# A change to a kernel

A Trainium2 kernel in raw Bass. Each change is traced through the code before it is run; then its result is given, and at the end why.

## The inputs

From the reference program:

~~~python
D_MODEL = 2048
BATCH = 1
SEQ = 256
DEPTH = 1
ATTN_HEAD_DIM = 64
D_ATTN = D_MODEL // 2
N_ATTN_HEADS = D_ATTN // ATTN_HEAD_DIM
ROT_DIM = ATTN_HEAD_DIM // 4
ROPE_THETA = 500000.0
DILATED_PATTERNS = ((128, 1), (512, 4), (2048, 16))
ATTN_BLOCK = 128
SSM_HEAD_DIM = 64
D_SSM = D_MODEL // 2
N_SSM_HEADS = D_SSM // SSM_HEAD_DIM
SSM_GROUPS = 4
SSM_STATE = 128
CONV_WIDTH = 4
SSD_CHUNK = 128
D_CONV = D_SSM + 2 * SSM_GROUPS * SSM_STATE
DT_MIN = 1e-3
DT_MAX = 1e-1
D_MIX = D_ATTN + D_SSM
D_IN = 3 * D_ATTN + D_SSM + D_CONV + N_SSM_HEADS
N_MEM = 256
N_CROSS_HEADS = 4
CROSS_HEAD_DIM = 128
D_CROSS = N_CROSS_HEADS * CROSS_HEAD_DIM
D_FF = 4 * D_MODEL
EPS = 1e-6
PLE_DIM = 256
RMS_EPS = 1e-6
N_HEADS = 16
QK_NOPE_DIM = 128
QK_ROPE_DIM = 64
V_HEAD_DIM = 128
QK_HEAD_DIM = QK_NOPE_DIM + QK_ROPE_DIM
Q_LORA_RANK = 768
KV_LORA_RANK = 512
ROPE_THETA_2 = 10000.0
Q_BLOCK = 128
D_RNN = D_MODEL
RNN_BLOCKS = 16
RNN_BLOCK_DIM = D_RNN // RNN_BLOCKS
LRU_C = 8.0
def setup_inputs(seed=0):
    out = dict(first_inputs(seed))
    for name, value in second_inputs(seed + 1).items():
        if name != "x":
            out[name + "_2"] = value
    return out
def setup_inputs(seed=0):
    import zlib
    import numpy as np
    out = dict(_drawn_inputs(seed))
    spreads = {}
    factors = {'g_q': 4.307,
     'g_k': 3.848,
     'g_attn_out': 3.756,
     'conv_b': 3.072,
     'g_ssm_out': 4.007,
     'g_cross': 8.0,
     'g_mem': 8.0,
     'g_cq': 8.0,
     'g_ck': 8.0,
     'g_mlp': 2.855,
     'b_gate_2': 62.296,
     'q_norm_2': 8.0,
     'kv_norm_2': 5.996,
     'conv_b_2': 41.584,
     'b_rg_a_2': 200.0,
     'b_rg_x_2': 64.0,
     'ple_norm_2': 200.0,
     'w_rg_a_2': 64.0,
     'w_rg_x_2': 7.306,
     'lru_lambda_2': 60.336,
     'ffn_norm_2': 8.0,
     'w_peer_q_2': 4.476,
     'peer_subkeys_2': 4.473,
     'peer_u_2': 4.93,
     'peer_v_2': 4.438,
     'p_2': 6.385,
     'w_ple_gate_2': 8.0,
     'w_ple_proj_2': 6.396}
    for name, (base, spread) in spreads.items():
        noise = np.random.default_rng([zlib.crc32(name.encode()), seed]).standard_normal(out[name].shape)
        drawn = base * np.exp(spread * noise) if base else spread * noise
        out[name] = jnp.asarray(drawn.astype(out[name].dtype))
    for name, factor in factors.items():
        out[name] = (out[name] * factor).astype(out[name].dtype)
    return out
~~~

## The kernel

This version passes the check below. Parts that the changes do not touch are left out, as marked.

~~~python
from contextlib import ExitStack
import numpy as np
import concourse.bass as bass
from concourse import mybir
F32 = mybir.dt.float32
U32 = mybir.dt.uint32
I32 = mybir.dt.int32
R32 = mybir.dt.float32r
ALU = mybir.AluOpType
ACT = mybir.ActivationFunctionType
AXX = mybir.AxisListType.X
NEG = -1e30
EPS = 1e-6
T = 256
UNIT = 1024
# ... lines 16 to 22 stand in the diff
        ("b_gate", 32), ("conv_w2", 64), ("conv_b2", 16), ("b_a", 16), ("b_x", 16), ("lam", 16),
# ... lines 24 to 48 left out
        self.unit0, self.chunk0, self.done0 = unit0, chunk0, done0
# ... lines 50 to 54 left out
    def done(self, c):
        b, j = divmod(c, self.per)
        return self.after(self.unit0 + self.order.index((b, self.parts - 1)), j)
# ... lines 58 to 65 left out
def counted(items):
    at, out = 0, {}
    for name, n in items:
        out[name] = at
        at += n
    return out
SCORE = counted([("attn", 16), ("ssd", 20), ("ck", 5), ("cross", 4),
                 ("rglru", 16), ("kr", 1), ("mla", 24), ("score", 8)])
TURN = counted([("mem", 1), ("rx", 1), ("attn", 16), ("ssd", 16), ("cross", 4), ("mla", 16), ("rows", 8)])
TURN3 = counted([("qk", 8), ("acs", 2), ("bt", 1), ("xst", 4)])
OUTS = counted([("attn", 16), ("ssd", 16), ("cross", 4), ("mla", 16)])
SQ = counted([("mem", 2), ("attn", 2), ("ssm0", 1), ("ssm1", 1), ("ssm2", 1), ("ssm3", 1), ("q_norm", 2), ("kv_norm", 1), ("ple_norm", 8)])
PSQ = counted([("mem", 1), ("g_mix", 16), ("g_cross", 16), ("g_mlp", 16), ("attn_norm", 16), ("ffn_norm", 16), ("final", 16)])
ADDED = counted([(n, 1) for n in ("g_mix", "g_cross", "g_mlp", "attn_norm", "ffn_norm", "final")])
HSQ = counted([("ck", 1)])
NORM = counted([("mem", 1), ("g_mix", 1), ("attn", 1), ("ssm0", 1), ("ssm1", 1), ("ssm2", 1), ("ssm3", 1), ("g_cross", 1), ("g_mlp", 1), ("attn_norm", 1),
                ("q_norm", 1), ("kv_norm", 1), ("ffn_norm", 1), ("ple_norm", 1), ("final", 1)])
MLAS = [0] + [2 + 3 * (i - 1) for i in range(1, 8)]
# ... lines 84 to 90 stand in the diff
        self.e, self.own, self.n, self.met, self.last = e, own, 0, {}, None
    def wait_ge(self, sem, n):
        if n > self.met.get(id(sem), 0):
            self.met[id(sem)] = n
            self.e.wait_ge(sem, n)
    def prev(self):
        if self.last is not None:
            self.wait_ge(*self.last)
    def done(self, ins, sig=None):
        if sig is None:
            self.n += 1
            sig = (self.own, self.n)
        ins.then_inc(sig[0], 1)
        self.last = sig
# ... lines 105 to 126 left out
def build(nc, A, out):
    ctx = ExitStack()
    with ctx:
        def sb(name, shape, dt=F32):
            return ctx.enter_context(nc.sbuf_tensor(name, shape, dt))
        def sem(name):
            return ctx.enter_context(nc.semaphore(name))
        co, ncon = offsets(CONSTS)
        vo, nvec = offsets(VECS)
        L, NUNITS = stream()
# ... lines 137 to 141 left out
        HS = sb("HS", [128, 2, 16 * T], R32)
# ... lines 143 to 152 left out
        TMP = sb("TMP", [128, 2, 1024])
        RS = sb("RS", [128, 2, T])
        SM = sb("SM", [128, 512])
        GT = sb("GT", [128, T])
# ... lines 157 to 163 stand in the diff
        def bank(L, c):
            return PS[(L.chunk0 + c) % 3][:, :]
        def score_bank(k):
            return PS[4 + k % 2][:, :]
        def con(name):
            o, n = co[name]
            return CON[:, o:o + n]
        def vec(name, i=0, n=1):
            o = vo[name][0] + i
            return VEC[:, o:o + n]
# ... lines 174 to 182 left out
        mxa, mxs = [bigr(4096, 8), bigr(2048, 8)], [bigr(6144, 8), bigr(18432, 8)]
        memh = [bigr(0, 16), bigr(12288, 16)]
        cx, hid = [bigr(8192, 4), bigr(9216, 4)], [bigr(0, 32), bigr(8192, 32)]
        cqs = [HS[:, :, :].rearrange("p a b -> p (a b)")[:, o:o + 1536].rearrange("p (c t) -> p c t", t=T) for o in (2048, 3584)]
        ys, cks = [bigr(4096, 16), bigr(0, 16)], [bigr(9472, 4), bigr(8192, 4)]
# ... lines 188 to 191 left out
        QT, QK = chunks(0, 8), chunks(0, 16)
        VT = big(4096, 2048).rearrange("p (i d) -> p i d", i=2)
        Z, XBC = chunks(6144, 8), chunks(8192, 16)
# ... lines 195 to 199 left out
        SS, TURNS = CS1[:, 0, 64:80], CS1[:, 0, 96:112].rearrange("p (i d) -> p i d", i=2)
# ... lines 201 to 216 left out
        CKV, KR, C_Q = chunks(8192, 4), chunks(9216, 1), chunks(9472, 6)
# ... lines 218 to 241 left out
        def den(h):
            return SM[:, 256 + 8 * (h % 4):264 + 8 * (h % 4)]
# ... lines 244 to 266 left out
        s_con, s_vec, s_pos = sem("con_in"), sem("vec_in"), sem("positions_in")
        s_mem = [sem(f"mem{i}_in") for i in range(4)]
# ... lines 269 to 276 left out
        s_score, s_sfree = sem("score_filled"), [sem(f"score{i}_free") for i in range(2)]
# ... lines 278 to 288 stand in the diff
        s_zs, s_conv, s_silu = sem("z_silu"), sem("conv_done"), sem("xbc_silu")
        s_seg, s_segx, s_ssw, s_sst = sem("segments"), sem("segments_exp"), sem("ssd_weights"), sem("ssd_gated")
# ... lines 291 to 297 stand in the diff
        s_gelu, s_ym, s_gin, s_gate = sem("y_gelu"), sem("y_gated"), sem("gate_in"), sem("gate_sigmoid")
        s_yhi, s_ys = sem("y_high"), sem("y_cut")
        s_low, s_lowhi, s_lowcut = sem("low_scaled"), sem("low_high"), sem("low_cut")
# ... lines 301 to 304 left out
        s_vused, s_pused, s_diag, s_gates = sem("rows_used_by_vector"), sem("rows_used_by_tensor"), sem("diagonal"), sem("gates")
# ... lines 306 to 312 stand in the diff
        def rms_groups(nch):
# ... lines 314 to 331 left out
        def sync(e):
# ... lines 333 to 336 left out
            e.dma_start(CON[:, :], A["consts"]).then_inc(s_con, 16)
            for u in range(4, NUNITS):
                if u >= NRAW:
                    e.wait_ge(s_lo, u - NRAW + 1)
                e.dma_start(RAW[:, u % NRAW, 0:STREAM[u].shape[1]], STREAM[u]).then_inc(s_w[u % NRAW], 16)
# ... lines 342 to 346 left out
                if u == L["w2_low"].unit0 + 6:
# ... lines 348 to 351 left out
                    e.wait_ge(s_ofree, OUTS["attn"] + 16)
                    e.dma_start(con("mask"), A["mask2"]).then_inc(s_mask, 16)
# ... lines 354 to 356 left out
                if u == L["w2_pp"].unit0 + 6:
                    e.wait_ge(s_mm, L["w_pq"].end())
                    e.dma_start(PTF, A["pT"]).then_inc(s_p, 16)
            for i in range(4):
                if i < 3:
                    e.wait_ge(s_pout, i + 1)
                else:
                    e.wait_ge(s_gout, 1)
# ... lines 365 to 368 left out
        def gpsimd(e):
            g = Engine(e, s_g)
            def square_sums(name, m):
                for c in range(0, 16, m):
                    q = PSQ[name] + c // m + 1
                    sq = sq_slot(c, m)
                    g.wait_ge(s_psq, q)
                    for j in range(m):
                        sig = (s_padd, q) if j == m - 1 else None
                        g.prev()
                        if c + j == 0:
# ... lines 380 to 385 stand in the diff
                if i == 4:
                    g.wait_ge(s_psq, PSQ["mem"] + 1)
                g.prev()
                if i == 0:
                    g.done(e.tensor_tensor(NSUM[:, :], MEM[:, 0, :], MEM[:, 0, :], ALU.mult))
                elif i < 4:
                    g.done(e.tensor_tensor(RS[:, 0, :], MEM[:, i, :], MEM[:, i, :], ALU.mult))
                    g.prev()
                    g.done(e.tensor_tensor(NSUM[:, :], NSUM[:, :], RS[:, 0, :], ALU.add))
                else:
# ... lines 396 to 404 stand in the diff
                slot, count, before = place[q]
# ... lines 406 to 409 left out
                elif slot >= 4:
                    e.wait_ge(s_mm, L["w_pq" if slot == 4 else "w2_pp"].end())
# ... lines 412 to 420 stand in the diff
        def tensor(e):
# ... lines 422 to 470 left out
            def normed(name):
                def src(k):
                    pe.wait_ge(s_nlo, NORMED[name] + k + 1)
                    return hs[0][:, k, :], hs[1][:, k, :]
                return src
            def cut_by(x, sem, count):
                def src(k):
# ... lines 478 to 480 left out
            def ones(n, q, sq, m, first, last):
                if first:
                    pe.wait_ge(s_nfree, n)
# ... lines 484 to 486 left out
                p.then_inc(s_sq, 1)
            def norm_end(name):
                pe.wait_ge(s_padd, PSQ[name] + 16)
# ... lines 490 to 496 stand in the diff
                p.then_inc(s_turn, 1)
            def mem_sum():
                pe.wait_ge(s_con, 16)
                pe.wait_ge(s_padd, PSQ["mem"] + 1)
                mm(norm_bank[:, 0:T], con("ones"), NSUM[:, :], True, False)
                for j in range(2):
                    pe.wait_ge(s_square, SQ["mem"] + j + 1)
                    for k in range(4):
                        p = mm(norm_bank[:, 0:T], con("ones"), tmp(j)[:, k, :], False, j == 1 and k == 3)
                    p.then_inc(s_sq, 1)
# ... lines 507 to 519 stand in the diff
# ... lines 520 to 525 left out
            def prepared(G):
                for _ in range(4):
                    yield
                for a in range(2):
                    pe.wait_ge(s_qkr, G + 1)
                    if G + a == 0:
                        pe.wait_ge(s_nfree, NORM["g_mix"] + 1)
                    pe.wait_ge(s_free3, TURN3["qk"] + 2 * G + a)
# ... lines 534 to 539 left out
            def softmax_head(name, h, score, P, PT, causal, vl, lo, rows, ahead=2):
# ... lines 541 to 553 left out
                pe.wait_ge(s_ofree, OUTS[name] + h)
# ... lines 555 to 562 left out
            def attn(h):
                c, lo = h // 2, 64 * (h % 2)
                def score(b):
                    pe.wait_ge(s_free3, TURN3["qk"] + 2 * (h // 4) + 2)
# ... lines 567 to 597 left out
            def ssd_x(n):
# ... lines 599 to 601 left out
                pe.wait_ge(s_nfree, NORM["attn"] + 1)
# ... lines 603 to 605 left out
            def ssd_head(h):
                g, c, lo = h // 4, h // 2, 64 * (h % 2)
# ... lines 608 to 629 left out
                pe.wait_ge(s_ofree, OUTS["ssd"] + h)
# ... lines 631 to 644 left out
            def rms_steps(name, n, sizes, j0, nch):
                for j, m in enumerate(sizes):
                    yield
                    ones(NORM[name] + n, SQ[name] + j0 + j, tmp((j + (name == "kv_norm")) % 2), m, j == 0,
                         j == len(sizes) - 1)
                for _ in rms_groups(nch):
                    yield
# ... lines 652 to 658 left out
                yield from rms_steps("attn", 0, [4, 4], 0, 8)
# ... lines 660 to 717 left out
            def mixed(k):
                if k < 8:
                    pe.wait_ge(s_mxa, 1 if k == 0 else 2 if k < 4 else 3)
# ... lines 721 to 738 left out
            def cross(h):
# ... lines 740 to 750 left out
                pe.wait_ge(s_cqsq, h + 1)
# ... lines 752 to 754 left out
                p.then_inc(s_cqsum, 1)
# ... lines 756 to 765 left out
                pe.wait_ge(s_ofree, OUTS["cross"] + h)
# ... lines 767 to 803 left out
            def rope2(k, buf):
                score_free(k)
                mm(score_bank(k)[:, 0:T], con("rot2"), buf, True, True).then_inc(s_score, 1)
            def low_norms():
                yield from rms_steps("q_norm", 0, [4, 2], 0, 6)
                yield from rms_steps("kv_norm", 0, [4], 0, 4)
# ... lines 810 to 880 left out
            def value(q, n, k):
                i, slot, p = n // 8, place[q][0], turn[q]
                if (n, k) == (0, 0):
                    pe.wait_ge(s_sfree[0], SCORE["score"] // 2 + 4)
                    pe.wait_ge(s_sfree[1], SCORE["score"] // 2 + 4)
                    pe.wait_ge(s_tfree, TURN["rows"] + 8)
                    pe.wait_ge(s_ofree, OUTS["mla"] + 16)
                if (n, k) == (8, 0):
                    for c in (13, 14, 15):
                        bank_done(L["w2_pp"], c)
                    pe.wait_ge(s_nfree, NORM["ple_norm"])
# ... lines 892 to 904 left out
            def half_sum(i, j):
# ... lines 906 to 909 left out
                p.then_inc(s_sq, 1)
# ... lines 911 to 934 left out
        def scalar(e):
# ... lines 936 to 941 left out
            def act(o, i, f, sig=None, bias=0.0, scale=1.0, acc=None):
                s.prev()
                if acc is not None:
                    s.done(e.activation(o, i, f, bias=bias, scale=scale, accum_out=acc), sig)
                else:
                    s.done(e.activation(o, i, f, bias=bias, scale=scale), sig)
# ... lines 948 to 952 left out
            def high(u):
                if made[0] <= u < NUNITS:
                    made[0] = u + 1
                    n = STREAM[u].shape[1]
                    s.wait_ge(s_w[u % NRAW], 16 * (u // NRAW + 1))
                    if u >= NPAIR:
                        s.wait_ge(s_mm, unit_end[u - NPAIR])
                    copy(HL[:, u % NPAIR, 0, 0:n], RAW[:, u % NRAW, 0:n], (s_hi, u + 1))
# ... lines 961 to 977 left out
            def normed_high(name, gain, c, m=1, fresh=None):
                n = NORMED[name]
# ... lines 980 to 996 stand in the diff
                    normed_high(name, name, c)
                return evac
            def x_high(c):
                s.wait_ge(s_x[c // 4], 16)
                act(hs[0][:, c, :], X[:, c, :], ACT.Identity, (s_nhi, NORMED["g_mix"] + c + 1), scale=vec("g_mix", c))
# ... lines 1002 to 1013 stand in the diff
# ... lines 1014 to 1017 left out
            def head_rstd(src, nch, k, q, n, dst, rows):
                act(tmp(1), src[:, :, :], ACT.Square, (s_hsquare, q + 1))
# ... lines 1020 to 1032 stand in the diff
                for a in range(2):
                    t = TURN3["qk"] + 2 * G + a + 1
# ... lines 1035 to 1038 left out
            def softmax_head(name, h, P, PT, scale, masked, causal, o, lo, rows, ahead=2):
                k, n = SCORE[name] + (MLAH[h] if name == "mla" else h), HEAD[name] + h
                s.wait_ge(s_max, n + 1)
                for i in range(2):
                    d = den(h)
                    if masked:
                        act(P[:, i * T:i * T + T], P[:, i * T:i * T + T], ACT.Exp, (s_exp, EXP[name] + h + 1) if i else None,
                            bias=d[:, i:i + 1], acc=d[:, 2 + i:3 + i])
                    else:
                        if h >= 3:
                            s.wait_ge(s_turn, TURN[name] + h - 2)
                        act(P[:, i * T:i * T + T], score_bank(k)[:, i * T:i * T + T], ACT.Exp, sig_score(k) if i else None,
                            bias=d[:, i:i + 1], scale=scale, acc=d[:, 2 + i:3 + i])
# ... lines 1052 to 1055 left out
                if h:
                    s.wait_ge(s_out, OUTS[name] + h)
                copy(PT[:, 0:w], tr_bank[:, 0:w], (s_tfree, t + 1))
                yield
                s.wait_ge(s_out, OUTS[name] + h + 1)
                copy(o, out_bank[lo:lo + rows, 0:T], (s_ohi, h + 1) if name == "mla" else (s_ofree, OUTS[name] + h + 1))
                yield
            def attn(h):
                lo = 64 * (h % 2)
# ... lines 1065 to 1089 left out
            def ssd_head(h):
                k, t = SCORE["ssd"] + h + h // 4 + 1, TURN["ssd"] + h
                s.wait_ge(s_seg, h + 1)
                if h >= 3:
                    s.wait_ge(s_out, OUTS["ssd"] + h - 2)
# ... lines 1095 to 1099 left out
                if h:
                    s.wait_ge(s_out, OUTS["ssd"] + h)
# ... lines 1102 to 1104 left out
            def head_norm(name, src):
                k = SCORE[name]
                head_rstd(src, 4, k, HSQ[name], 128, SM[0:4, 0:T], 4)
# ... lines 1108 to 1120 stand in the diff
                    yield
            def ssm_norm(g):
                if g == 0:
                    s.wait_ge(s_mxa, 3)
# ... lines 1125 to 1137 stand in the diff
                while h < 16 or live:
                    if h < 16 and ready[0] > h // 4:
                        live.append(attn(h))
# ... lines 1141 to 1190 left out
            for j in range(2):
                if j:
                    s.wait_ge(s_padd, PSQ["mem"] + 1)
                act(tmp(j), MEM[:, 8 + 4 * j:12 + 4 * j, :], ACT.Square, (s_square, SQ["mem"] + j + 1))
            high(4)
# ... lines 1196 to 1203 stand in the diff
                act(XBC[:, c:c + m, :], XBC[:, c:c + m, :], ACT.Silu, (s_silu, n))
# ... lines 1205 to 1209 left out
            def evac_v(c):
                block, i = divmod(c, 2)
                s.wait_ge(s_mm, L["w_v"].done(c))
                s.wait_ge(s_tfree, TURN["rx"] + 1)
                act(VT[:, i, 256 * block:256 * block + 256], bank(L["w_v"], c)[:, 0:256], ACT.Identity, sig_bank(L["w_v"], c),
                    scale=SM[:, 289 + i:290 + i])
# ... lines 1216 to 1219 left out
            def evac_qk(c):
                block, i = divmod(c, 2)
                G, a = divmod(block, 2)
                s.wait_ge(s_mm, L["w_qk"].done(c))
                if G >= 2:
                    s.wait_ge(s_turn3, TURN3["qk"] + 2 * G - 2)
                act(TG[G % 2][:, 512 * i + 256 * a:512 * i + 256 * a + 256], bank(L["w_qk"], c)[:, 0:256], ACT.Identity,
                    sig_bank(L["w_qk"], c), scale=SM[:, 289 + i:290 + i])
            def evac_cv(c):
                block, i = divmod(c, 2)
                s.wait_ge(s_mm, L["w_cv"].done(c))
                s.wait_ge(s_tfree, TURN["mem"] + 1)
# ... lines 1232 to 1254 left out
                yield from head_norm("ck", CK)
# ... lines 1256 to 1262 stand in the diff
            def cross(h):
                k, n, t, d, P = SCORE["cross"] + h, HEAD["cross"] + h, TURN["cross"] + h, den(h), CP[h % 3]
                while cq[0] <= h:
# ... lines 1266 to 1273 stand in the diff
                    s.wait_ge(s_turn, t - 2)
                for i in range(2):
                    act(P[:, i * T:i * T + T], score_bank(k)[:, i * T:i * T + T], ACT.Exp, sig_score(k) if i else None,
                        bias=d[:, i:i + 1], scale=d[:, 6 + i:7 + i], acc=d[:, 2 + i:3 + i])
                yield
                s.wait_ge(s_turn, t + 1)
                if h:
                    s.wait_ge(s_out, OUTS["cross"] + h)
                copy(CPT, tr_bank, (s_tfree, t + 1))
                yield
                s.wait_ge(s_out, OUTS["cross"] + h + 1)
                copy(cx[0][:, h, :], out_bank[:, 0:T], (s_cxhi, h + 1))
                yield
            g_cr = pipeline(cross(h) for h in range(4))
# ... lines 1288 to 1294 stand in the diff
                def evac_up(c):
                    n, buf = 32 * half + c + 1, tmp(c % 2)
# ... lines 1297 to 1299 left out
                dense(up, evac_up)
# ... lines 1301 to 1307 stand in the diff
            def rglru():
# ... lines 1309 to 1359 left out
            s.wait_ge(s_mm, L["w2_ga"].end())
# ... lines 1361 to 1369 stand in the diff
            s.wait_ge(s_mm, L["w2_rnn_o"].end())
# ... lines 1371 to 1387 left out
            s.wait_ge(s_lowcut, 5)
# ... lines 1389 to 1399 left out
            dense(L["w2_ao"], evac_ao, g_ml)
# ... lines 1401 to 1407 stand in the diff
                for i in range(2):
# ... lines 1409 to 1434 left out
            s.wait_ge(s_mm, L["w_pq"].end())
# ... lines 1436 to 1441 left out
            def half_square(i, j):
                s.wait_ge(s_tbf, 4 * i + j + 1)
                if j >= 2:
                    s.wait_ge(s_sq, SQ["ple_norm"] + 4 * i + j - 1)
# ... lines 1446 to 1467 left out
            for j in range(4):
                if j == 2:
                    high(pg.unit0 + 2)
                half_square(1, j)
# ... lines 1472 to 1480 stand in the diff
                s.wait_ge(s_res, c + 1)
                squared("final", c)
# ... lines 1483 to 1490 stand in the diff
            made = [0]
# ... lines 1492 to 1496 left out
            def ts(o, i, s1, s2, op0, op1=None, sig=None):
                v.prev()
                if s2 is None:
                    v.done(e.tensor_scalar(o, i, s1, None, op0), sig)
                else:
                    v.done(e.tensor_scalar(o, i, s1, s2, op0, op1), sig)
# ... lines 1503 to 1511 left out
            def recip(o, i, sig=None):
                v.prev()
                v.done(e.reciprocal(o, i), sig)
            def total(o, i, op, negate=False, sig=None):
                v.prev()
                v.done(e.tensor_reduce(o, i, AXX, op, negate=negate), sig)
# ... lines 1518 to 1544 left out
            def normed_low(name, c):
                n = NORMED[name] + c + 1
# ... lines 1547 to 1559 stand in the diff
# ... lines 1560 to 1565 left out
            def columns(c0, t):
                v.wait_ge(s_turn, t + 1)
                copy(SM[:, c0:c0 + 2], tr_bank[:, 0:256:128], (s_tfree, t + 1))
            def first():
# ... lines 1570 to 1580 left out
                v.wait_ge(s_con, 16)
# ... lines 1582 to 1602 left out
            def head_rstd(k, dst, n):
                v.wait_ge(*sig_score(k))
                recip(dst, dst, (s_rb, n))
            def prepared(G):
# ... lines 1607 to 1616 stand in the diff
                    xi = x[:, 512 * i:512 * i + 512].rearrange("p (q h d) -> p q h d", q=2, h=4)
                    tt(xi, xi, vec("g_qk", 0, 128).rearrange("p (q d) -> p q d", q=2).unsqueeze(2).to_broadcast([128, 2, 4, 64]),
# ... lines 1619 to 1657 left out
            def attn(h):
# ... lines 1659 to 1697 left out
            def ssd_head(h):
                g, c, lo = h // 4, h // 2, 64 * (h % 2)
# ... lines 1700 to 1712 left out
                if h:
                    v.wait_ge(s_turn, TURN["ssd"] + h)
                ts(XW, XST[:, 0, h * 64:h * 64 + 64], E_[:, 127:128], DTT[:, 0, h:h + 1], ALU.mult, ALU.mult)
                if h >= 2:
                    v.wait_ge(s_out, OUTS["ssd"] + h - 1)
# ... lines 1718 to 1724 left out
                v.wait_ge(s_out, OUTS["ssd"] + h + 1)
# ... lines 1726 to 1729 left out
            def head_norm(name, src, n):
# ... lines 1731 to 1734 left out
                for c in range(4):
                    v.wait_ge(s_score, k + 2 + c)
# ... lines 1737 to 1747 stand in the diff
                        stt(buf[:, c, :], src[:, c0 + c, :], gain(c0 + c), RS[:, r, :], ALU.mult, ALU.mult,
                            (s_half, half + j + 1) if c == m - 1 else None)
                    v.wait_ge(s_halfhi, half + j + 1)
                    tt(lo[:, c0:c0 + m, :], buf[:, 0:m, :], hi[:, c0:c0 + m, :].bitcast(F32), ALU.subtract,
                       (sem, j0 + j + 1))
                    yield
            def ssm_norm(g):
                hi, lo = [x[:, 2 * g:2 * g + 2, :] for x in mxs]
                for c in (2 * g, 2 * g + 1):
                    v.wait_ge(s_zs, c // 2 + 1)
# ... lines 1758 to 1769 stand in the diff
# ... lines 1770 to 1822 left out
# ... lines 1823 to 1830 stand in the diff
                scaled(CX, L, n)
                ts(o, CX, w(3), b, ALU.mult, ALU.add)
# ... lines 1833 to 1871 left out
            def cross(h):
                k, n, d, P = SCORE["cross"] + h, HEAD["cross"] + h, den(h), CP[h % 3]
                while cq[0] <= h:
# ... lines 1875 to 1882 stand in the diff
                recip(d[:, 4:6], d[:, 2:4])
# ... lines 1884 to 1974 left out
            def rope2(k, buf, sig):
# ... lines 1976 to 1979 left out
# ... lines 1980 to 1987 stand in the diff
# ... lines 1988 to 2086 left out
            def value(q, n, k):
                i, h = divmod(n, 8)
                row, sig = arrived(q)
# ... lines 2090 to 2168 left out
            low(pg + 2)
# ... lines 2170 to 2185 stand in the diff
                tt(o, o, RS[:, 0, :].unsqueeze(1).to_broadcast([128, 4, T]), ALU.mult, (s_pout, i + 1))
def constants():
# ... lines 2188 to 2206 left out
    c["iota"] = np.broadcast_to(np.arange(16), (128, 16))
# ... lines 2208 to 2215 stand in the diff
    d = p[:, None, None] + 128 * np.arange(2)[None, :, None] - t[None, None, :]
# ... lines 2217 to 2220 left out
def kernel(**inp):
# ... lines 2222 to 2280 left out
    vec = {
# ... lines 2282 to 2303 left out
~~~

## The check

Each version is built for the chip and then run in the instruction-level simulator with its race detector on. The run must end, and the outputs must be finite and agree with the reference within bounds. A version can fail by a data race, a semaphore race, a deadlock, NaN or inf, wrong values, a read of memory that it has not written, or a refusal by the build. The simulator fills memory that was never written with NaN and refuses most reads of bytes that still belong to an earlier tile.

## Change 1, to the kernel above

~~~diff
--- before.py
+++ after.py
@@ -16,7 +16,7 @@
 NRAW = 5
 NPAIR = 4
 CONSTS = [("ident", 128), ("ones", 128), ("rot2", 128), ("triu", 128), ("sel1", 7), ("mask", 512),
-          ("iota", 16), ("invf", 8), ("eps", 1), ("eps128", 1), ("eps64", 1)]
+          ("iota", 16), ("invf", 8), ("eps", 1), ("minus_half", 1)]
 VECS = [("g_mix", 16), ("g_cross", 16), ("g_mem", 16), ("g_mlp", 16), ("attn_norm", 16), ("ffn_norm", 16),
         ("ple_norm", 16), ("final_norm", 16), ("g_qk", 128), ("g_attn", 8), ("g_ssm", 8),
         ("conv_w", 64), ("conv_b", 16), ("d_skip", 8), ("g_cq", 1), ("g_ck", 1), ("q_norm", 6), ("kv_norm", 4),
@@ -84,7 +84,8 @@
 MLAH = [1 + 3 * (h // 2) + 2 * (h % 2) - (h == 15) for h in range(16)]
 HEAD, EXP = {"attn": 0, "cross": 16, "mla": 20}, {"attn": 0, "mla": 16}
 HALF = counted([("attn", 3), ("ssm0", 2), ("ssm1", 2), ("ssm2", 2), ("ssm3", 2)])
-RXN = {"mem": 1, "g_mix": 2, "g_cross": 3, "g_mlp": 4, "attn_norm": 5, "ffn_norm": 6, "ple_norm": 7}
+ROOT = counted([("mem", 1), ("g_mix", 1), ("qk", 4), ("attn", 1), ("ssm0", 1), ("ssm1", 1), ("ssm2", 1), ("ssm3", 1), ("g_cross", 1),
+                ("cross", 4), ("g_mlp", 1), ("attn_norm", 1), ("q_norm", 1), ("kv_norm", 1), ("ffn_norm", 1), ("ple_norm", 1), ("final", 1)])
 NORMED = counted([(n, 16) for n in ("g_mix", "g_cross", "g_mlp", "attn_norm", "ffn_norm", "ple_norm")])
 class Engine:
     def __init__(self, e, own=None):
@@ -157,7 +158,6 @@
         KEEP = sb("KEEP", [128, 4, T])
         GA = sb("GA", [128, 2, 128])
         NSUM = sb("NSUM", [128, T])
-        WARM = sb("WARM", [128, 1])
         RX, CX = KEEP[:, 2, :], KEEP[:, 3, :]
         PS = [ctx.enter_context(nc.psum_tensor(f"ps{i}", [128, 512], F32)) for i in range(8)]
         norm_bank, tr_bank, out_bank = PS[3][:, :], PS[6][:, :], PS[7][:, :]
@@ -278,11 +278,11 @@
         s_turn, s_tfree = sem("turn_filled"), sem("turn_free")
         s_out, s_ofree = sem("out_filled"), sem("out_free")
         s_square, s_sq, s_nfree = sem("squares_ready"), sem("squares_summed"), sem("norm_free")
-        s_nhi, s_nlo, s_rx = sem("normed_high"), sem("normed_low"), sem("rstd_ready")
+        s_nhi, s_nlo, s_root = sem("normed_high"), sem("normed_low"), sem("roots_taken")
         s_rb = sem("head_rstd_ready")
         s_v, s_a = sem("vector_op"), sem("scalar_op")
         s_sin = sem("sin_ready")
-        s_gsq, s_gsum, s_grt, s_qkr = sem("qk_squares"), sem("qk_squares_summed"), sem("qk_roots"), sem("qk_roped")
+        s_gsq, s_gsum, s_qkr = sem("qk_squares"), sem("qk_means"), sem("qk_roped")
         s_turn3, s_free3 = sem("turn3_filled"), sem("turn3_free")
         s_max, s_exp, s_prob = sem("row_max"), sem("row_exp"), sem("probs_ready")
         s_acs = sem("decay_sums")
@@ -291,7 +291,7 @@
         s_memhi, s_memlo = sem("mem_high"), sem("mem_low")
         s_half, s_mxa, s_mxs = sem("rms_scaled"), sem("attn_cut"), sem("ssm_cut")
         s_cxhi = sem("cross_high")
-        s_cqsq, s_cqsum, s_crt = sem("cq_squares"), sem("cq_squares_summed"), sem("cq_roots")
+        s_cqsq, s_cqsum, s_cmean = sem("cq_squares"), sem("cq_squares_summed"), sem("cq_means")
         s_hsq, s_hhi, s_hid = sem("hidden_squared"), sem("hidden_high"), sem("hidden_cut")
         s_xr, s_rgm, s_rga, s_rgs, s_rgq, s_y = (sem("xr_conv"), sem("rg_mult"),
                                                        sem("rg_exp"), sem("rg_arg"), sem("rg_sqrt"), sem("rg_scanned"))
@@ -306,7 +306,7 @@
         s_acc, s_tb, s_tbf = sem("values_joined"), sem("values_turned"), sem("values_added")
         s_gexp, s_gact = sem("gates_exp"), sem("acts_gelu")
         s_phi, s_pin, s_sig, s_res = sem("p_high"), sem("p_cut"), sem("ple_sigmoid"), sem("ple_added")
-        s_pout, s_xg, s_rstd, s_gout = sem("out_ready"), sem("x_gained"), sem("final_rstd"), sem("out_by_gpsimd")
+        s_pout, s_xg, s_gout = sem("out_ready"), sem("x_gained"), sem("out_by_gpsimd")
         s_ang, s_lin, s_lexp, s_alog = sem("angles_ready"), sem("log1p_in"), sem("log1p_exp"), sem("a_log_exp")
         s_psq, s_padd, s_g, s_nsum = sem("squares_to_add"), sem("squares_added"), sem("gpsimd_op"), sem("norm_summed")
         s_halfhi, s_hsquare, s_hsum = sem("rms_high"), sem("head_squares"), sem("head_squares_summed")
@@ -380,6 +380,10 @@
                             g.done(e.tensor_copy(NSUM[:, :], sq[:, 0, :]), sig)
                         else:
                             g.done(e.tensor_tensor(NSUM[:, :], NSUM[:, :], sq[:, j, :], ALU.add), sig)
+            def root(x, name, n=0, sig=None):
+                g.wait_ge(*((s_nfree, NORM[name] + 1) if sig is None else sig))
+                g.prev()
+                g.done(e.tensor_tensor(x, x, con("minus_half").to_broadcast([128, x.shape[-1]]), ALU.pow), (s_root, ROOT[name] + n + 1))
             for i in range(8):
                 if i == 0:
                     g.wait_ge(s_mem[0], 16)
@@ -396,9 +400,26 @@
                     g.done(e.tensor_tensor(NSUM[:, :], NSUM[:, :], tmp(1)[:, i - 4, :], ALU.add),
                            (s_padd, PSQ["mem"] + 1) if i == 7 else None)
             g.wait_ge(s_sq, SQ["mem"] + 1)
+            g.wait_ge(s_con, 16)
+            root(KEEP[:, 0, :], "mem")
             square_sums("g_mix", 1)
-            for name in ("g_cross", "g_mlp", "attn_norm", "ffn_norm"):
+            root(RX, "g_mix")
+            for G in range(4):
+                root(SS, "qk", G, (s_gsum, G + 1))
+            root(RS[:, 1, :], "attn")
+            for i in range(4):
+                root(RS[:, i % 2, :], f"ssm{i}")
+            square_sums("g_cross", 1)
+            root(RX, "g_cross")
+            for h in range(4):
+                root(den(h)[:, 6:8], "cross", h, (s_cmean, h + 1))
+            for name in ("g_mlp", "attn_norm"):
                 square_sums(name, 1)
+                root(RX, name)
+            root(RS[:, 1, :], "q_norm")
+            root(RS[:, 0, :], "kv_norm")
+            square_sums("ffn_norm", 1)
+            root(RX, "ffn_norm")
             e.wait_ge(s_turn, TURN["rows"] + 8)
             for q, (table, n, k) in enumerate(gathers):
                 i, h = divmod(n, 8)
@@ -412,9 +433,11 @@
                 e.indirect_dma_start(out=ROWS[slot], out_offset=None, in_=A["peer_" + table],
                                      in_offset=bass.IndirectOffsetOnAxis(ap=EX[:, i, 16 * h + k:16 * h + k + 1], axis=0)
                                      ).then_inc(s_row[slot], 16)
+            root(RX, "ple_norm")
             square_sums("final", 1)
+            root(RS[:, 0, :], "final")
             g.wait_ge(s_xg, 16)
-            g.wait_ge(s_rstd, 1)
+            g.prev()
             e.tensor_tensor(OUT[:, 12:16, :], OUT[:, 12:16, :], RS[:, 0, :].unsqueeze(1).to_broadcast([128, 4, T]),
                             ALU.mult).then_inc(s_gout, 1)
         @block.tensor
@@ -490,7 +513,7 @@
                 pe.wait_ge(s_nfree, NORM[name])
                 mm(norm_bank[:, 0:T], con("ones"), NSUM[:, :], True, True).then_inc(s_nsum, 1)
             def columns(row, n, t):
-                pe.wait_ge(s_rx, n)
+                pe.wait_ge(s_root, n)
                 pe.wait_ge(s_tfree, t)
                 for i in range(2):
                     p = tr(tr_bank[:, i * 128:i * 128 + 128], row[:, i * 128:i * 128 + 128])
@@ -507,13 +530,13 @@
             def first():
                 for _ in range(9):
                     yield
-                columns(KEEP[:, 0, :], RXN["mem"], TURN["mem"])
+                columns(KEEP[:, 0, :], ROOT["mem"] + 1, TURN["mem"])
                 yield
                 yield
                 norm_end("g_mix")
                 yield
                 yield
-                columns(RX, RXN["g_mix"], TURN["rx"])
+                columns(RX, ROOT["g_mix"] + 1, TURN["rx"])
                 yield
                 yield
                 yield
@@ -980,17 +1003,6 @@
                 for j in range(c, c + m):
                     act(hn_of(name)[0][:, j, :], X[:, j, :], ACT.Identity, (s_nhi, n + j + 1), scale=vec(gain, j))
                 squared(name, c, m)
-            def rstd(name, n, groups, dst, div, sums=s_sq):
-                s.wait_ge(sums, groups)
-                act(dst, norm_bank[:, 0:T], ACT.Sqrt, (s_nfree, NORM[name] + n + 1), bias=con("eps"), scale=1.0 / div)
-            def warm():
-                act(WARM[:, :], con("ones")[:, 0:1], ACT.Sqrt)
-            def norm_end(name, L=None):
-                if L is not None:
-                    warm()
-                    high(L.unit0 + 3)
-                s.wait_ge(s_nlo, NORMED[name] + 16)
-                rstd(name, 0, ADDED[name] + 1, RX, 2048, s_nsum)
             def residual(name, L, war=None):
                 def evac(c):
                     bank_done(L, c)
@@ -1002,12 +1014,12 @@
             def first():
                 for _ in range(3):
                     yield
+                s.wait_ge(s_sq, SQ["mem"] + 2)
                 for c in range(8):
                     x_high(8 + c)
                     squared("g_mix", 2 * c)
                     squared("g_mix", 2 * c + 1)
                     yield
-                norm_end("g_mix")
                 yield
                 yield
                 yield
@@ -1020,13 +1032,9 @@
                 s.wait_ge(s_score, k + 1)
                 act(dst, score_bank(k)[0:rows, 0:T], ACT.Sqrt, sig_score(k), bias=con("eps")[0:rows, :], scale=1.0 / n)
             def prepared(G):
-                t = SS.rearrange("p (i a) -> p i a", i=2)
                 s.wait_ge(s_qkr, G)
                 act(TMP[:, 0, :], TG[G % 2], ACT.Square, (s_gsq, G + 1))
                 yield
-                s.wait_ge(s_gsum, G + 1)
-                act(t[:, :, 0:4], t[:, :, 0:4], ACT.Sqrt, bias=con("eps64"))
-                act(t[:, :, 4:8], t[:, :, 4:8], ACT.Sqrt, (s_grt, G + 1), bias=con("eps"), scale=1.0 / 64)
                 yield
                 yield
                 yield
@@ -1108,13 +1116,11 @@
                 yield
                 for c in range(4):
                     yield
-            def rms_steps(name, n, src, sizes, j0, r, div, half, halves, hi, sem, war, t0=0):
+            def rms_steps(name, src, sizes, j0, half, halves, hi, sem, t0=0):
                 q = SQ[name] + j0
                 for j, m in enumerate(sizes):
                     act(tmp((j + t0) % 2)[:, 0:m, :], src[:, 4 * j:4 * j + m, :], ACT.Square, (s_square, q + j + 1))
                     yield
-                s.wait_ge(*war)
-                rstd(name, n, q + len(sizes), RS[:, r, :], div)
                 for j, (c, m) in enumerate(rms_groups(hi.shape[1])):
                     s.wait_ge(s_half, half + j + 1)
                     copy(hi[:, c:c + m, :], tmp((j + halves) % 2)[:, 0:m, :], (sem, half + j + 1))
@@ -1125,13 +1131,12 @@
                 else:
                     s.wait_ge(s_mxs, 2 * g)
                 s.wait_ge(s_sst, 2 * g + 2)
-                yield from rms_steps(f"ssm{g}", 0, Z[:, 2 * g:2 * g + 2, :], [2], 0, g % 2, 256, HALF[f"ssm{g}"], 1,
-                                     mxs[0][:, 2 * g:2 * g + 2, :], s_halfhi, (s_qkr, 4))
+                yield from rms_steps(f"ssm{g}", Z[:, 2 * g:2 * g + 2, :], [2], 0, HALF[f"ssm{g}"], 1,
+                                     mxs[0][:, 2 * g:2 * g + 2, :], s_halfhi)
             def attn_norm():
                 while not attended[0]:
                     yield
-                yield from rms_steps("attn", 0, QT, [4, 4], 0, 1, 1024, HALF["attn"], 0, mxa[0], s_halfhi,
-                                     (s_ofree, OUTS["attn"] + 16))
+                yield from rms_steps("attn", QT, [4, 4], 0, HALF["attn"], 0, mxa[0], s_halfhi)
                 attended[1] = True
             def attn_heads():
                 live, h = [], 0
@@ -1196,8 +1201,6 @@
             high(5)
             for c in range(8):
                 x_high(c)
-            s.wait_ge(s_con, 16)
-            rstd("mem", 0, SQ["mem"] + 2, KEEP[:, 0, :], 2048)
             g_bg = mixers()
             def silu(c, m, made, n):
                 s.wait_ge(s_conv, made)
@@ -1256,7 +1259,6 @@
             g_end = ending()
             dense(L["w_out"], residual("g_cross", L["w_out"]), g_end)
             drain(g_end)
-            norm_end("g_cross", L["w_cq"])
             cq = [0]
             def evac_cq(c):
                 cq[0] = c + 1
@@ -1266,8 +1268,6 @@
                     yield
                 bank_done(L["w_cq"], h)
                 act(tmp(0)[:, h, :], CQ[:, h, :], ACT.Square, (s_cqsq, h + 1))
-                s.wait_ge(s_cqsum, h + 1)
-                act(d[:, 6:8], norm_bank[:, 2 * h:2 * h + 2], ACT.Sqrt, (s_crt, h + 1), bias=con("eps128"))
                 yield
                 s.wait_ge(s_max, n + 1)
                 if h >= 3:
@@ -1288,7 +1288,6 @@
             dense(L["w_cq"], evac_cq, g_cr)
             drain(g_cr)
             dense(L["w_co"], residual("g_mlp", L["w_co"]))
-            norm_end("g_mlp", L["w_up0"])
             s.wait_ge(s_mm, L["w_co"].end())
             for half in range(2):
                 up = L[f"w_up{half}"]
@@ -1301,7 +1300,7 @@
                 if half:
                     s.wait_ge(s_hid, 64)
                 dense(L[f"w_down{half}"], residual("attn_norm", L["w_down1"]) if half else None)
-            norm_end("attn_norm", L["w2_low"])
+            high(L["w2_low"].unit0 + 3)
             s.wait_ge(s_lin, 2)
             act(SM[:, 288:304], SM[:, 288:304], ACT.Exp, (s_lexp, 2))
             dense(L["w2_low"])
@@ -1361,9 +1360,9 @@
             def low_norms():
                 s.wait_ge(s_ys, 4)
                 s.wait_ge(s_y, 16)
-                yield from rms_steps("q_norm", 0, C_Q, [4, 2], 0, 1, 768, 11, 0, cqs[0], s_halfhi, (s_ys, 4))
+                yield from rms_steps("q_norm", C_Q, [4, 2], 0, 11, 0, cqs[0], s_halfhi)
                 s.wait_ge(s_lowcut, 3)
-                yield from rms_steps("kv_norm", 0, CKV, [4], 0, 0, 512, 14, 0, cks[0], s_halfhi, (s_ys, 4), 1)
+                yield from rms_steps("kv_norm", CKV, [4], 0, 14, 0, cks[0], s_halfhi, 1)
             g_low = low_norms()
             dense(L["w2_rnn_o"], None, g_low)
             drain(g_low)
@@ -1401,7 +1400,6 @@
             s.wait_ge(s_mm, L["w2_ao"].end())
             s.wait_ge(s_qp, 8)
             dense(L["w2_out"], residual("ffn_norm", L["w2_out"]))
-            norm_end("ffn_norm", L["w_pq"])
             def rows():
                 for _ in range(4):
                     yield
@@ -1472,9 +1470,6 @@
                 for c in range(4 * j, 4 * j + 4):
                     act(hg[0][:, c, :], X[:, c, :], ACT.Identity, (s_nhi, NORMED["ple_norm"] + c + 1),
                         scale=vec("ple_norm", c))
-            s.wait_ge(s_nlo, NORMED["ple_norm"] + 16)
-            s.wait_ge(s_sq, SQ["ple_norm"] + 8)
-            act(RX, PS[7][:, 0:T], ACT.Sqrt, (s_nfree, NORM["ple_norm"] + 1), bias=con("eps"), scale=1.0 / 2048)
             def evac_pg(c):
                 bank_done(L["w2_pg"], c)
                 act(GT[:, :], GT[:, :], ACT.Sigmoid, (s_sig, c + 1))
@@ -1483,8 +1478,6 @@
                 act(OUT[:, c, :], X[:, c, :], ACT.Identity, (s_xg, c + 1), scale=vec("final_norm", c))
             high(pg.unit0 + 3)
             dense(pg, evac_pg)
-            warm()
-            rstd("final", 0, ADDED["final"] + 1, RS[:, 0, :], 2048, s_nsum)
         @block.vector
         def vector(e):
             v = Engine(e, s_v)
@@ -1547,13 +1540,21 @@
                 hi, lo = hn_of(name)
                 v.wait_ge(s_nhi, n)
                 stt(lo[:, c, :], X[:, c, :], vec(name, c), hi[:, c, :].bitcast(F32), ALU.mult, ALU.subtract, (s_nlo, n))
+            def mean(dst, src, div, sig):
+                ts(dst, src, 1.0 / div, EPS, ALU.mult, ALU.add, sig)
+            def norm_mean(dst, name, div):
+                mean(dst, norm_bank[:, 0:T], div, (s_nfree, NORM[name] + 1))
+            def rooted(name, n=0):
+                v.wait_ge(s_root, ROOT[name] + n + 1)
             def norm_end(name, L=None):
                 normed_low(name, 15)
                 if L is not None:
                     low(L.unit0 + 2)
+                v.wait_ge(s_nsum, ADDED[name] + 1)
+                norm_mean(RX, name, 2048)
+                if L is not None:
                     low(L.unit0 + 3)
-                v.wait_ge(s_nfree, NORM[name] + 1)
-                recip(RX, RX, (s_rx, RXN[name]))
+                rooted(name)
             def add_x(L, c):
                 v.wait_ge(s_mm, L.done(c))
                 tt(X[:, c, :], X[:, c, :], bank(L, c)[:, 0:T], ALU.add, sig_bank(L, c))
@@ -1607,10 +1608,12 @@
                 x = TG[G % 2]
                 h = x.rearrange("p (i a d) -> p i a d", i=2, a=8)
                 v.wait_ge(s_gsq, G + 1)
-                total(SS, TMP[:, 0, :].rearrange("p (a d) -> p a d", d=64), ALU.add, False, (s_gsum, G + 1))
-                yield
-                v.wait_ge(s_grt, G + 1)
-                recip(SS, SS)
+                total(SS, TMP[:, 0, :].rearrange("p (a d) -> p a d", d=64), ALU.add, False)
+                t = SS.rearrange("p (i a) -> p i a", i=2)
+                ts(t[:, :, 0:4], t[:, :, 0:4], 64 * EPS, None, ALU.add)
+                mean(t[:, :, 4:8], t[:, :, 4:8], 64, (s_gsum, G + 1))
+                yield
+                rooted("qk", G)
                 xa = x.rearrange("p (a d) -> p a d", d=64)
                 tt(xa, xa, SS.unsqueeze(2).to_broadcast([128, 16, 64]), ALU.mult)
                 for i in range(2):
@@ -1737,11 +1740,12 @@
                     stt(src[:, c, :], src[:, c, :], g, score_bank(k + 1 + c)[:, 0:T], ALU.mult, ALU.mult,
                         sig_score(k + 1 + c))
                     yield
-            def rms_steps(name, n, src, sums, r, gain, half, halves, hi, lo, sem, j0):
+            def rms_steps(name, src, sums, r, div, gain, half, halves, hi, lo, sem, j0):
                 for _ in range(sums):
                     yield
-                v.wait_ge(s_nfree, NORM[name] + n + 1)
-                recip(RS[:, r, :], RS[:, r, :])
+                v.wait_ge(s_sq, SQ[name] + sums)
+                norm_mean(RS[:, r, :], name, div)
+                rooted(name)
                 for j, (c0, m) in enumerate(rms_groups(lo.shape[1])):
                     buf = tmp((j + halves) % 2)
                     for c in range(m):
@@ -1758,12 +1762,12 @@
                     tt(Z[:, c, :], Z[:, c, :], XBC[:, c, :], ALU.mult, (s_sst, c + 1))
                 if g == 0:
                     v.wait_ge(s_turn3, TURN3["qk"] + 8)
-                yield from rms_steps(f"ssm{g}", 0, Z[:, 2 * g:2 * g + 2, :], 1, g % 2,
+                yield from rms_steps(f"ssm{g}", Z[:, 2 * g:2 * g + 2, :], 1, g % 2, 256,
                                      lambda c: vec("g_ssm", 2 * g + c), HALF[f"ssm{g}"], 1, hi, lo, s_mxs, 2 * g)
             def attn_norm():
                 while not attended[0]:
                     yield
-                yield from rms_steps("attn", 0, QT, 2, 1, lambda c: vec("g_attn", c), HALF["attn"], 0, *mxa, s_mxa, 0)
+                yield from rms_steps("attn", QT, 2, 1, 1024, lambda c: vec("g_attn", c), HALF["attn"], 0, *mxa, s_mxa, 0)
                 attended[1] = True
             def attn_heads():
                 live, h = [], 0
@@ -1823,8 +1827,9 @@
             low(5)
             for c in range(8):
                 normed_low("g_mix", c)
-            v.wait_ge(s_nfree, NORM["mem"] + 1)
-            recip(KEEP[:, 0, :], KEEP[:, 0, :], (s_rx, RXN["mem"]))
+            v.wait_ge(s_sq, SQ["mem"] + 2)
+            norm_mean(KEEP[:, 0, :], "mem", 2048)
+            rooted("mem")
             g_bg = mixers()
             dt = L["w_dt"]
             def conv(L, n, o, w, b, sig):
@@ -1875,8 +1880,9 @@
                     yield
                 v.wait_ge(s_score, k + 1)
                 total(d[:, 0:2], score_bank(k).rearrange("p (a k) -> p a k", a=2), ALU.max, True)
-                v.wait_ge(s_crt, h + 1)
-                recip(d[:, 6:8], d[:, 6:8])
+                v.wait_ge(s_cqsum, h + 1)
+                ts(d[:, 6:8], norm_bank[:, 2 * h:2 * h + 2], 128 * EPS, None, ALU.add, None, (s_cmean, h + 1))
+                rooted("cross", h)
                 tt(d[:, 0:2], d[:, 0:2], d[:, 6:8], ALU.mult, (s_max, n + 1))
                 yield
                 v.wait_ge(*sig_score(k))
@@ -1980,8 +1986,8 @@
                 tt(buf, buf, CS1[:, 0, :], ALU.mult)
                 tt(buf, buf, rt, ALU.add, sig)
             def low_norms():
-                yield from rms_steps("q_norm", 0, C_Q, 2, 1, lambda c: vec("q_norm", c), 11, 0, *cqs, s_lowcut, 0)
-                yield from rms_steps("kv_norm", 0, CKV, 1, 0, lambda c: vec("kv_norm", c), 14, 0, *cks, s_lowcut, 3)
+                yield from rms_steps("q_norm", C_Q, 2, 1, 768, lambda c: vec("q_norm", c), 11, 0, *cqs, s_lowcut, 0)
+                yield from rms_steps("kv_norm", CKV, 1, 0, 512, lambda c: vec("kv_norm", c), 14, 0, *cks, s_lowcut, 3)
                 rope2(SCORE["kr"], KR[:, 0, :], (s_kr, 1))
             def evac_yo(c):
                 v.wait_ge(s_mm, L["w2_rnn_o"].done(c))
@@ -2170,16 +2176,18 @@
             normed_lows(2)
             normed_lows(3)
             low(pg + 3)
-            v.wait_ge(s_nfree, NORM["ple_norm"] + 1)
-            recip(RX, RX, (s_rx, RXN["ple_norm"]))
+            v.wait_ge(s_sq, SQ["ple_norm"] + 8)
+            mean(RX, PS[7][:, 0:T], 2048, (s_nfree, NORM["ple_norm"] + 1))
+            rooted("ple_norm")
             def evac_pg(c):
                 scaled(GT[:, :], L["w2_pg"], c)
                 v.wait_ge(s_sig, c + 1)
                 tt(PRJ[:, c, :], PRJ[:, c, :], GT[:, :], ALU.mult)
                 tt(X[:, c, :], X[:, c, :], PRJ[:, c, :], ALU.add, (s_res, c + 1))
             dense(L["w2_pg"], evac_pg)
-            v.wait_ge(s_nfree, NORM["final"] + 1)
-            recip(RS[:, 0, :], RS[:, 0, :], (s_rstd, 1))
+            v.wait_ge(s_nsum, ADDED["final"] + 1)
+            norm_mean(RS[:, 0, :], "final", 2048)
+            rooted("final")
             v.wait_ge(s_xg, 16)
             for i in range(3):
                 o = OUT[:, 4 * i:4 * i + 4, :]
@@ -2208,8 +2216,7 @@
     f = (np.float32(500000.0) ** (np.float32(-2.0) * np.arange(8, dtype=np.float32) / np.float32(16))).astype(np.float32)
     c["invf"] = np.broadcast_to(f, (128, 8))
     c["eps"] = np.full((128, 1), EPS)
-    c["eps128"] = np.full((128, 1), 128 * EPS)
-    c["eps64"] = np.full((128, 1), 64 * EPS)
+    c["minus_half"] = np.full((128, 1), -0.5)
     return np.concatenate([np.asarray(c[n], np.float32).reshape(128, k) for n, k in CONSTS], axis=1)
 def constants2():
     p, t = np.arange(128), np.arange(256)
~~~

### Trace

1. Hunks in order. CONSTS: eps128, eps64 out, minus_half in. RXN becomes ROOT. WARM goes. s_rx, s_grt, s_crt, s_rstd go; s_root, s_cmean come. GpSimd: `root` does an in-place `ALU.pow` on KEEP[:,0], RX, SS, RS and den columns 6:8. Tensor: `columns` waits on s_root. Scalar: `rstd`, `warm`, `norm_end` go, with the square roots in prepared, cross, rms_steps and ple; one s_sq wait is added in `first`; the s_con wait goes. Vector: `mean`, `norm_mean`, `rooted` replace the reciprocals and now read norm_bank and PS[7]. constants() follows CONSTS.

2. Does s_root count in the order that GpSimd issues? ROOT gives mem 0, g_mix 1, qk 2..5, attn 6, ssm0..3 7..10, g_cross 11, cross 12..15, g_mlp 16, attn_norm 17, q_norm 18, kv_norm 19, ffn_norm 20, ple_norm 21, final 22. The code issues `root(KEEP[:, 0, :], "mem")`, g_mix, `for G in range(4)`, attn, ssm0..3, g_cross, four cross, g_mlp, attn_norm, q_norm, kv_norm, ffn_norm, ple_norm, final: 23 increments from one engine, each behind `g.prev()`. The first is 1, cross h=2 is 15, the last is 23. The counts agree, and one incrementing engine leaves no ambiguity.

3. Is `root` well formed? con("minus_half") is [128,1], broadcast to x.shape[-1]: 256 for RX, 16 for SS, 2 for den. All operands are fp32 SBUF, so the rule in the Trainium skill's page on PSUM that GpSimd cannot reach PSUM is kept; Vector does the PSUM read. `g.wait_ge(s_con, 16)` precedes the first use. The skill does not say whether pow is accepted on this engine; nothing printed refuses it.

4. Do the values agree? Vector forms x/div + EPS, GpSimd raises it to -0.5. For qk, columns 0:4 get sum + 64*EPS and 4:8 get sum/64 + EPS, as the former biases gave. cross gets sum + 128*EPS. All bases are positive, so the power is finite.

5. Do s_nfree waiters still hold? norm_mean increments NORM[name]+1 on completion of the bank read. mem gives 1, g_mix 2, attn 3, ssm0 4, final 15. Tensor's `pe.wait_ge(s_nfree, NORM[name])` before writing norm_bank now waits for Vector's read. Each Vector read is preceded by s_sq or s_nsum at the same group count as before. This closes.

6. Could the GpSimd order deadlock? Root mem waits for s_nfree 1. Vector gets there after s_sq SQ["mem"]+2, from Tensor, whose mem_sum needs s_padd 1 and the two scalar squares, all issued earlier. Squares for g_mix come from `first` on Scalar. Root ple_norm comes after the gathers, whose consumer `value` precedes the ple read. No cycle is found.

7. Vector `norm_end` calls low(unit0+3) while Scalar no longer pre-makes that unit for w_cq, w_up0 and w_pq. Does Scalar make it without Vector? `high` needs s_w and s_mm of unit0-1, both behind; the next Scalar item is `dense` for that layer or, for w2_low, the kept `high(L["w2_low"].unit0 + 3)` ahead of the s_lin wait. The body of dense is left out, so this is not fully checked.

8. Removed Scalar waits and TMP. s_nsum had covered GpSimd's reads of square slots. The next Scalar writes: for g_mix, prepared(0) comes after evac_qk, which reads SM[:,289] made from RX, hence after the root and the sums. For g_cross, `bank_done(L["w_cq"], h)` follows Vector's evacuation after `rooted`. For mem, `s.wait_ge(s_sq, SQ["mem"] + 2)` stands before the first g_mix square. In rms_steps, Vector waits for s_sq before reusing tmp, and Scalar waits for s_half. These close.

9. s_con leaves Scalar. Its remaining visible reader, con("eps") in head_rstd, waits for s_score from Tensor, which has waited for s_con. The former `war` waits for RS: Vector now writes RS in its own chain, and the attention sums follow Scalar's own output copies. These close.

10. norm_bank in cross. Before: Scalar squared head h, waited s_cqsum h+1, read the bank, and only then squared h+1, so Tensor's write for h+1 (behind `pe.wait_ge(s_cqsq, h + 1)`) followed the read. Now Vector reads `norm_bank[:, 2 * h:2 * h + 2]` and s_cmean is awaited, of the other engines, by GpSimd alone. What keeps Tensor's head 1 sum off the bank while Vector reads head 0? The PSUM page makes a TensorE write and a VectorE read of one bank and quadrant a collision even at other columns.

11. Run it. Scalar: Square 0, `yield`, then `s.wait_ge(s_max, n + 1)`, which Vector raises after its read. If the pipeline steps older heads first, and cross(1) starts a step later, s_max for head 0 is awaited before Square 1, so s_cqsq 2 follows the read; likewise heads 2 and 3. If cq jumps by two between steps, cross(0) and cross(1) could both square in one step with no wait between; then Tensor's write and Vector's read would be unordered. `pipeline`, `dense` and Tensor's preceding cross lines are left out, so this stays open.

12. SS and den reuse: SS is rewritten by Vector after its own `rooted` and the multiplication; den(h) returns after four heads. GpSimd's final multiplication has `g.prev()`, which waits for s_root 23, and s_xg 16. These close.

13. Forecast: counts, order, values and space hold. The riskiest new access is Vector's read of norm_bank in cross, closed by `s.wait_ge(s_max, n + 1)` if heads are stepped one apart; otherwise a bank race comes first. A pass is somewhat likelier.

Verdict before the run: it passes the check (chance of passing: 60 in 100).

### Result

The version passed the check.

## Why change 1 passed

A near version failed with a data race:

~~~text
RaceCondition: Single-core race (core 0)
WRITE(KEEP) without proper synchronization with prior op READ(KEEP) which is DVE instruction #32, but this WRITE is only synchronized with DVE instructions through #31.
Prior Instruction I-32169 : DVE TensorTensor wait:S[norm_free]>=1 out=[dt.float32@BIG_set+16384:[[20480, 128], [1, 256]]] in=[dt.float32@ps0_set:[[512, 128], [1, 256]], dt.float32@KEEP_set:[[1024, 128], [1, 256]]] op=AluOpType.mult  update:S[bank0_evacuated]++1
[cut]
~~~

From that version to this one:

~~~diff
--- before.py
+++ after.py
@@ -17,5 +17,5 @@
 NPAIR = 4
 CONSTS = [("ident", 128), ("ones", 128), ("rot2", 128), ("triu", 128), ("sel1", 7), ("mask", 512),
-          ("iota", 16), ("invf", 8), ("eps", 1), ("eps128", 1), ("eps64", 1)]
+          ("iota", 16), ("invf", 8), ("eps", 1), ("minus_half", 1)]
 VECS = [("g_mix", 16), ("g_cross", 16), ("g_mem", 16), ("g_mlp", 16), ("attn_norm", 16), ("ffn_norm", 16),
         ("ple_norm", 16), ("final_norm", 16), ("g_qk", 128), ("g_attn", 8), ("g_ssm", 8),
@@ -384,5 +384,5 @@
                 g.wait_ge(*((s_nfree, NORM[name] + 1) if sig is None else sig))
                 g.prev()
-                g.done(e.tensor_tensor(x, x, x, ALU.pow), (s_root, ROOT[name] + n + 1))
+                g.done(e.tensor_tensor(x, x, con("minus_half").to_broadcast([128, x.shape[-1]]), ALU.pow), (s_root, ROOT[name] + n + 1))
             for i in range(8):
                 if i == 0:
@@ -401,4 +401,5 @@
                            (s_padd, PSQ["mem"] + 1) if i == 7 else None)
             g.wait_ge(s_sq, SQ["mem"] + 1)
+            g.wait_ge(s_con, 16)
             root(KEEP[:, 0, :], "mem")
             square_sums("g_mix", 1)
@@ -1300,4 +1301,5 @@
                     s.wait_ge(s_hid, 64)
                 dense(L[f"w_down{half}"], residual("attn_norm", L["w_down1"]) if half else None)
+            high(L["w2_low"].unit0 + 3)
             s.wait_ge(s_lin, 2)
             act(SM[:, 288:304], SM[:, 288:304], ACT.Exp, (s_lexp, 2))
@@ -1828,4 +1830,5 @@
             v.wait_ge(s_sq, SQ["mem"] + 2)
             norm_mean(KEEP[:, 0, :], "mem", 2048)
+            rooted("mem")
             g_bg = mixers()
             dt = L["w_dt"]
@@ -2214,6 +2217,5 @@
     c["invf"] = np.broadcast_to(f, (128, 8))
     c["eps"] = np.full((128, 1), EPS)
-    c["eps128"] = np.full((128, 1), 128 * EPS)
-    c["eps64"] = np.full((128, 1), 64 * EPS)
+    c["minus_half"] = np.full((128, 1), -0.5)
     return np.concatenate([np.asarray(c[n], np.float32).reshape(128, k) for n, k in CONSTS], axis=1)
 def constants2():
~~~

The easiest place to break was KEEP[:, 0, :], which changes engines in the middle of its life. Vector writes the mean with `norm_mean(KEEP[:, 0, :], "mem", 2048)`. GpSimd waits for that increment of s_nfree and raises the same bytes to the power in place with `root(KEEP[:, 0, :], "mem")`. Later Vector operations multiply by them.

In the near version Vector had no `rooted("mem")` after `norm_mean`. The message shows a DVE TensorTensor, a multiply of ps0 by 256 elements of KEEP, whose only printed wait is `S[norm_free]>=1`. That is Vector's own count from `norm_mean`, so it says nothing about GpSimd. The KEEP write is ordered with DVE only through #31, while the read is #32. The cut message does not print the writer; it is likely the pow of `root`, which waits for s_nfree 1.

Here `rooted("mem")` makes Vector wait for s_root 1 before `mixers()`, so the pow is complete before any later Vector read. The rule, from the message and the code: a semaphore that the reader's own engine raised does not order another engine's in-place rewrite; the reader must wait on the rewriter's count, or on a count that another engine raised after such a wait. The reverse edge, s_nfree, orders only the mean before the pow.

The trace in hindsight. The forecast was right. Yet no step tests the deciding place: steps 2 and 6 count s_root and the order of roots, but never ask whether Vector waits before multiplying by KEEP[:, 0, :]. Step 13 names another riskiest access, norm_bank in cross.

Recounted: ROOT reaches 23 increments, cross h=2 waits for 15, and mem for 1; these agree with step 2.

Steps 6, 7, 8 and 11 rest partly on left-out lines (`value`, `dense`, `bank_done`, `pipeline`). The pass settles, for the simulator, the pow on GpSimd of step 3, the unit order of step 7 and the order of the cross sums that step 11 left open. It settles none of them for the chip.

To carry over. When a step of an in-place value moves to another engine, check that every later reader waits on the new engine's completion count, or on a count that another engine raised after such a wait, including a reader on the engine that wrote the value before the move.
